# A change to a kernel

A Trainium2 kernel in Tile. Each change is traced through the code before it is run; then its result is given, and at the end why.

## The inputs

From the reference program:

~~~python
D_MODEL = 2048
BATCH = 1
SEQ = 512
DEPTH = 1
CHUNK = 64
GDN_HEAD_DIM = 128
GDN_WIDTH = D_MODEL // 2
GDN_HEADS = GDN_WIDTH // GDN_HEAD_DIM
SC_WIDTH = D_MODEL - GDN_WIDTH
GDN_CONV = 4
SC_CONV = 3
FFN_CONV = 3
N_MEM = 256
XATTN_HEADS = 4
XATTN_HEAD_DIM = D_MODEL // XATTN_HEADS
D_FF = ((8 * D_MODEL // 3 + 255) // 256) * 256
N_MIX_IN = 4 * GDN_WIDTH + 2 * GDN_HEADS + 3 * SC_WIDTH
EPS = 1e-6
kernel_name = 'hybrid_gdn_shortconv_memxattn_convffn'
_drawn_inputs = setup_inputs
def setup_inputs(seed: int = 0) -> dict:
    key = jax.random.key(seed)
    ks = jax.random.split(key, 24)
    L, D = DEPTH, D_MODEL
    out_scale = (3 * DEPTH) ** -0.5
    def normal(k, shape, std):
        return jax.random.normal(k, shape, jnp.float32) * std
    def gain(k, shape):
        return 1.0 + normal(k, shape, 0.02)
    dt = jnp.exp(jax.random.uniform(ks[6], (L, GDN_HEADS), jnp.float32,
                                    math.log(1e-3), math.log(1e-1)))
    return {
        'x': normal(ks[0], (BATCH, SEQ, D), 1.0),
        'mem': normal(ks[1], (BATCH, N_MEM, D), 1.0),
        'mix_norm': gain(ks[2], (L, D)),
        'w_mix_in': normal(ks[3], (L, D, N_MIX_IN), D ** -0.5),
        'gdn_conv': normal(ks[4], (L, GDN_CONV, 3 * GDN_WIDTH), GDN_CONV ** -0.5),
        'gdn_a_log': jnp.log(jax.random.uniform(ks[5], (L, GDN_HEADS), jnp.float32, 1.0, 16.0)),
        'gdn_dt_bias': dt + jnp.log(-jnp.expm1(-dt)),
        'gdn_out_norm': gain(ks[7], (L, GDN_HEAD_DIM)),
        'sc_conv': normal(ks[8], (L, SC_CONV, SC_WIDTH), SC_CONV ** -0.5),
        'w_mix_out': normal(ks[9], (L, D, D), D ** -0.5 * out_scale),
        'xattn_norm': gain(ks[10], (L, D)),
        'mem_norm': gain(ks[11], (L, D)),
        'w_xq': normal(ks[12], (L, D, D), D ** -0.5),
        'w_xk': normal(ks[13], (L, D, D), D ** -0.5),
        'w_xv': normal(ks[14], (L, D, D), D ** -0.5),
        'w_xo': normal(ks[15], (L, D, D), D ** -0.5 * out_scale),
        'ffn_norm': gain(ks[16], (L, D)),
        'w_ffn_up': normal(ks[17], (L, D, 2 * D_FF), D ** -0.5),
        'ffn_conv': normal(ks[18], (L, FFN_CONV, 2 * D_FF), FFN_CONV ** -0.5),
        'w_ffn_down': normal(ks[19], (L, D_FF, D), D_FF ** -0.5 * out_scale),
        'final_norm': gain(ks[20], (D,)),
    }
def setup_inputs(seed=0):
    import zlib
    import numpy as np
    out = dict(_drawn_inputs(seed))
    spreads = {}
    factors = {'mix_norm': 3.627,
     'gdn_out_norm': 24.706,
     'xattn_norm': 8.0,
     'mem_norm': 8.0,
     'ffn_norm': 21.286,
     'final_norm': 8.252}
    for name, (base, spread) in spreads.items():
        noise = np.random.default_rng([zlib.crc32(name.encode()), seed]).standard_normal(out[name].shape)
        drawn = base * np.exp(spread * noise) if base else spread * noise
        out[name] = __import__('jax').numpy.asarray(drawn.astype(out[name].dtype))
    for name, factor in factors.items():
        out[name] = (out[name] * factor).astype(out[name].dtype)
    return out
~~~

## The kernel

This version passes the check below. Parts that the changes do not touch are left out, as marked.

~~~python
from contextlib import ExitStack
import numpy as np
import concourse.bass as bass
import concourse.tile as tile
from concourse import mybir
from concourse._compat import with_exitstack
F32 = mybir.dt.float32
F32R = mybir.dt.float32r
AF = mybir.ActivationFunctionType
ALU = mybir.AluOpType
AX = mybir.AxisListType
P = 128
S = 512
D = 2048
KT = D // P
H = 8
# ... lines 17 to 19 left out
DFF = 5632
NF = DFF // P
# ... lines 22 to 26 left out
B = 32
NB = P // B
G = 2
CB = B // G
# ... lines 31 to 38 left out
M_ID, M_U, M_ADDU, M_STRU, M_BLK = range(5)
NMASK = 5
def masks():
# ... lines 42 to 48 left out
    out[:, M_BLK] = row // B == col // B
    return out
def identities():
    out = np.zeros((P // G, G, CB, B), np.float32)
    for c in range(B):
        out[:, c // CB, c % CB, c] = 1.0
    return out.reshape(P, CB * B)
@with_exitstack
def trunk(ctx: ExitStack, tc: tile.TileContext, g):
    nc = tc.nc
    cpool = ctx.enter_context(tc.tile_pool(name="cpool", bufs=1))
    tp = ctx.enter_context(tc.tile_pool(name="tp", bufs=64))
    wp = ctx.enter_context(tc.tile_pool(name="wp", bufs=3))
    sp = ctx.enter_context(tc.tile_pool(name="sp", bufs=2))
    psm = ctx.enter_context(tc.tile_pool(name="psm", bufs=3, space=bass.MemoryType.PSUM))
    psg = ctx.enter_context(tc.tile_pool(name="psg", bufs=5, space=bass.MemoryType.PSUM))
    dpool = ctx.enter_context(tc.tile_pool(name="dpool", bufs=1, space=bass.MemoryType.DRAM))
# ... lines 66 to 68 left out
    nd_d = [dpool.tile([4, 4, NB, B, B], F32, tag=f"nd_d{i}", name=f"nd_d{i}") for i in range(2)]
    xd_d = [dpool.tile([4, 4, NB, B, B], F32, tag=f"xd_d{i}", name=f"xd_d{i}") for i in range(2)]
# ... lines 71 to 73 left out
    y_d = dpool.tile([H, P, S], F32, tag="y_d", name="y_d")
    x2t_d = dpool.tile([4, P, D], F32, tag="x2t_d", name="x2t_d")
    hf_d = dpool.tile([NF // 2, 7, P, S // 2], F32, tag="hf_d", name="hf_d")
    gc_d = dpool.tile([4, H, P], F32, tag="gc_d", name="gc_d")
    uid = [0]
    def nm(s):
        uid[0] += 1
        return f"{s}_{uid[0]}"
    def T(s, dt=F32):
        return tp.tile([P, S], dt, tag="t", name=nm(s))
    def PM(s="pm"):
        return psm.tile([P, S], F32, tag="pm", name=nm(s))
    def PG(s="pg"):
        return psg.tile([P, S], F32, tag="pg", name=nm(s))
    def v4(ap):
        return ap.rearrange("p (j c) -> p j c", j=4)
# ... lines 90 to 102 left out
    def mrep(i):
        return mk[:, i : i + 1, :].broadcast_to([P, 4, P])
# ... lines 105 to 108 left out
    def wpiece(src):
        st = wp.tile([P, 1024], F32, tag="wst", name=nm("wst"), bufs=WST)
# ... lines 111 to 115 left out
        hi = wp.tile([P, 1024], F32R, tag="whi", name=nm("whi"))
        lo = wp.tile([P, 1024], F32R, tag="wlo", name=nm("wlo"))
        nc.scalar.copy(hi, st)
        nc.vector.tensor_tensor(lo, st, f(hi), op=ALU.subtract)
        return hi, lo
    def split(t, s):
        th, tl = T(s + "h", F32R), T(s + "l", F32R)
        nc.scalar.copy(th, t)
        nc.vector.tensor_tensor(tl, t, f(th), op=ALU.subtract)
        return th, tl
    def mm3(ps, wh, wl, xh, xl, first, last):
        nc.tensor.matmul(ps, wh, xh, start=first, stop=False)
        nc.tensor.matmul(ps, wh, xl, start=False, stop=False)
        nc.tensor.matmul(ps, wl, xh, start=False, stop=last)
    def mm2(ps, wh, wl, x, first, last):
        n = x.shape[1] // 2
        nc.tensor.matmul(ps, wh, x, start=first, stop=False, skip_group_check=True)
        nc.tensor.matmul(ps[:, n:], wl, x[:, :n], start=False, stop=last, skip_group_check=True)
    def mm2s(ps, hi, lo, xs, first, last):
        n = xs[0].shape[1] // 2
        for k, x in enumerate(xs):
            nc.tensor.matmul(ps, hi[:, k * P : (k + 1) * P], x, start=first and k == 0, stop=False, skip_group_check=True)
# ... lines 138 to 152 left out
    def weave(chain, wait):
        chains.append([chain, clock[0] + wait, True])
# ... lines 155 to 167 left out
    def piece():
        while order and len(ahead) < 2:
            ahead.append(wpiece(order.pop(0)))
        return ahead.pop(0)
# ... lines 172 to 177 left out
    def rsqrt_begin(ms, ps, scale, bias):
        n = ms.shape[1]
        y, t = (T(s2)[:, :n] if n >= 256 else sp.tile([P, n], F32, tag=f"rs{n}{s2}", name=nm(s2)) for s2 in ("rsy", "rst"))
        nc.scalar.activation(y, ps, AF.Ln, scale=scale, bias=bias)
        nc.scalar.activation(y, y, AF.Exp, scale=-0.5)
# ... lines 183 to 203 left out
    def add_squares(acc, x, first):
        if first:
# ... lines 206 to 215 left out
    def mem_parts(i):
        for k in range(2):
            mw = T("mw", F32R)
            sl = slice(k * NMEM, (k + 1) * NMEM)
            c = col(C_MEMN + 2 * i + k)
            nc.scalar.activation(mw[:, :NMEM], m2s[i][:, sl], AF.Identity, scale=c)
            nc.vector.scalar_tensor_tensor(mw[:, NMEM:], m2s[i][:, sl], c, f(mw)[:, :NMEM], op0=ALU.mult, op1=ALU.subtract)
            mws.append(mw)
    early, eraw = {}, {}
    def early_load(i, q, c0=0, c1=1024):
        if c0 == 0:
            eraw[q, i] = wp.tile([P, 1024], F32, tag="wst", name=nm("wst"), bufs=WST)
# ... lines 228 to 232 left out
    for _ in range(WARM):
        nc.tensor.matmul(v4(warm), onesr, onesr.unsqueeze(1).broadcast_to([P, 4, P]), start=True, stop=True)
    with tc.manual_schedule(engines={mybir.EngineType.Activation, mybir.EngineType.DVE, mybir.EngineType.SP}):
# ... lines 236 to 253 left out
        nc.scalar.activation(na, col(C_ALOG, 8), AF.Exp)
# ... lines 255 to 258 left out
    def mem_cols():
        psr = PG("psrm")
        for mt in range(2):
            for k in range(2):
                c = slice(k * NMEM + mt * P, k * NMEM + (mt + 1) * P)
# ... lines 264 to 275 left out
    def mem_halves(t):
        th = T("kth", F32R)
        nc.scalar.copy(th[:, :NMEM], t)
        nc.vector.tensor_tensor(th[:, NMEM:], t, f(th)[:, :NMEM], op=ALU.subtract)
# ... lines 280 to 282 left out
    def values(w, then, beside):
        srcs = [w[r, i] for r in range(2, KT) for i in range(2)]
        out, sums, halves_ = [], [], []
        ps = [PG("psk") for _ in range(2)]
        for i in range(2):
            for k in range(8):
                for q in range(2):
                    hi, lo = early[q, 2 * i + k // 4]
                    c = slice(k % 4 * P, (k % 4 + 1) * P)
                    mm2(ps[q], hi[:, c], lo[:, c], mws[8 * i + k], i == 0 and k == 0, i == 1 and k == 7)
        sums += ps
        def finish():
            due = halves_.pop(0) if halves_ else None
            if sums:
                halves_.append(mem_sum(sums.pop(0), False))
            if due is not None:
                out.append(mem_halves(due))
        for j in range(len(srcs)):
# ... lines 301 to 311 left out
            mm2s(ps, *ready.pop(0), mws[8 * i : 8 * i + 8], i == 0, i == 1)
            if i == 1:
                sums.append(ps)
        while sums or halves_:
# ... lines 316 to 329 left out
        nc.vector.tensor_tensor(xacc, xacc, sq, op=ALU.add)
    def mem_squares(i):
        sq = T("sq")
        nc.scalar.activation(sq, m2s[i], AF.Square)
        nc.gpsimd.dma_start(macc, sq, accum_op=ALU.add)
    HK = KT // 2
    S2 = S // 2
    LO, HI = slice(0, S2), slice(S2, S)
    def norm_x(n):
        i = n // 2 + n % 2 * HK
        nc.vector.scalar_tensor_tensor(xts[i], xts[i], col(C_MIXN + i), r0[0], op0=ALU.mult, op1=ALU.mult)
    folds = [(hd, ng, q) for hd in range(XH) for ng in range(4) for q in range(2)]
    fold_w = []
    def fold_pieces(n):
        while len(fold_w) < min(n, len(folds)):
            fold_w.append(wpiece(g["w_xo"][folds[len(fold_w)]]))
    NG = 2 * H
    wba = T("wba").rearrange("p (k n) -> p k n", k=KT)
    nc.vector.memset(wba, 0.0)
    def beside_values(j):
        if j < 6:
            load_x(2 if j else 6)
        elif j == 6:
            nc.sync.dma_start(wba[:, :, 0:NG], g["w_ba"])
        elif j == 20:
            nc.sync.dma_start(mk, g["masks"])
        if 0 < j <= 8:
            squares(2 * j - 2)
# ... lines 358 to 370 stand in the diff
    ident = mk[:, M_ID, :]
    psba = PM("psba")
    def gate_rows(m):
        for n, k in enumerate((2 * m, 2 * m + HK, 2 * m + 1, 2 * m + 1 + HK)):
            nc.tensor.matmul(psba[n * B : (n + 1) * B], wba[:, k], xts[k], start=m == 0, stop=m == 3, skip_group_check=True)
    tt = nc.vector.tensor_tensor
    tbs, uss = [], []
    def open_pool(kept, name, bufs, **more):
        stack = ctx.enter_context(ExitStack())
        kept[:] = [stack, stack.enter_context(tc.tile_pool(name=nm(name), bufs=bufs, **more))]
    def TB(s, dt=F32):
        return tbs[1].tile([P, S], dt, tag="tb", name=nm(s))
    def US(t):
        return uss[1].tile([P, 1024], F32, tag="us", name=nm(t))
    xop = {}
    def operands():
        for r in (1, 2, 3, 4, 5, 6, 7):
            xop[r] = []
    def beside(t):
        o = T("xo", F32R)
        nc.scalar.copy(o[:, LO], t)
        tt(o[:, HI], t, f(o)[:, LO], op=ALU.subtract)
        return o
    def up_prepare(xa, xb):
        xop[1].append(beside(xa[:, LO]))
        xop[2].append(beside(xb[:, LO]))
        xop[3].append(beside(xb[:, HI]))
        tc_, td = TB("tc"), TB("td")
        tt(tc_[:, LO], xa[:, HI], xa[:, LO], op=ALU.subtract)
        tt(tc_[:, HI], xb[:, HI], tc_[:, LO], op=ALU.subtract)
        tt(td[:, LO], xa[:, HI], xb[:, HI], op=ALU.subtract)
        tt(td[:, HI], xb[:, LO], tc_[:, HI], op=ALU.subtract)
        for t, left, right in ((tc_, 5, 6), (td, 7, 4)):
            xop[left].append(beside(t[:, LO]))
            xop[right].append(beside(t[:, HI]))
    def raw(src):
        t = wp.tile([P, 1024], F32, tag="wst", name=nm("wst"), bufs=WST)
        nc.sync.dma_start(t, src)
        return t
    def wsplit(t):
        hi = wp.tile([P, 1024], F32R, tag="whi", name=nm("whi"))
        lo = wp.tile([P, 1024], F32R, tag="wlo", name=nm("wlo"))
        nc.scalar.copy(hi, t)
        tt(lo, t, f(hi), op=ALU.subtract)
        return hi, lo
    def pair_loads(blocks, pos):
        w11, w12, w21, w22 = blocks
        buf = US if pos else lambda t: wp.tile([P, 1024], F32, tag="wst", name=nm(t), bufs=WST)
        s1 = buf("s1")
        if pos == 1:
            nc.gpsimd.dma_start(s1, w21)
        else:
            nc.sync.dma_start(s1, w21)
            nc.gpsimd.dma_start(s1, w22, accum_op=ALU.add)
        a11, a22, a12 = raw(w11), raw(w22), raw(w12)
        if pos == 1:
            return a11, a12, a22, s1, s1
        s3 = buf("s3")
        nc.scalar.activation(s3, a11, AF.Identity, scale=-1.0)
        nc.gpsimd.dma_start(s3, w21, accum_op=ALU.add)
        return a11, a12, a22, s1, s3
    def begin_parts(first):
        a11, a12, a22, s1, s3 = first
        first += [wsplit(a11), wsplit(a12)]
        tt(a11, s1, a11, op=ALU.subtract)
        tt(a12, a12, a11, op=ALU.subtract)
    def begin_products(first):
        px, py = PG("px"), PM("py")
        def some(ps, w, r, low, k0, k1):
            dst, src = (ps[:, HI], LO) if low else (ps, slice(0, S))
            for k in range(k0, k1):
                nc.tensor.matmul(dst, w[low][:, k * P : (k + 1) * P], xop[r][k][:, src], start=low == 0 and k == 0, stop=low == 1 and k == HK - 1, skip_group_check=True)
        bx, by = (px, first[5], 1), (py, first[6], 2)
        for args, low, k0 in ((bx, 0, 0), (bx, 1, 0), (by, 0, 0), (bx, 0, HK - 1), (bx, 1, HK - 1), (by, 1, 0), (by, 0, HK - 1), (by, 1, HK - 1)):
            some(*args, low, k0, HK if k0 else HK - 1)
        first += [px, py]
    def product(ps, w, r, first):
        mm2s(ps, *w, xop[r], first, True)
    def together(t):
        tt(t[:, LO], t[:, LO], t[:, HI], op=ALU.add)
    def quad_left(pos, blocks, first, *between):
        if pos:
            a11, a12, a22, s1, s3 = pair_loads(blocks, pos)
            w1 = wsplit(a11)
            px = PG("px")
            product(px, w1, 1, True)
        else:
            a11, a12, a22, s1, s3, w1, w2, px, py = first
        ga = T("ga")
        nc.scalar.copy(ga, px)
        if pos:
            w2 = wsplit(a12)
            py = PM("py")
            product(py, w2, 2, True)
        between[0]()
        tt(ga, py, ga, op=ALU.add)
        together(ga)
# ... lines 468 to 475 stand in the diff
        else:
            s2 = a11
        product(px, wsplit(s2), 6, False)
        gb = T("gb")
        nc.scalar.copy(gb, px)
        between[2]()
        pz = PG("pz")
        product(pz, wsplit(s1), 5, True)
        ub = T("ub")
# ... lines 485 to 494 stand in the diff
            tt(a12, a12, s2, op=ALU.subtract)
        product(pz, wsplit(a12), 3, False)
        tt(gb, pz, gb, op=ALU.add)
        if whole:
            tt(ga[:, HI], gb[:, LO], gb[:, HI], op=ALU.add)
        else:
            together(gb)
        product(px, wsplit(a22), 4, False)
        ua = T("ua")
        nc.scalar.copy(ua[:, HI], px[:, HI])
        tt(ua[:, LO], px[:, LO], ua[:, HI], op=ALU.add)
        if whole:
            tt(ua[:, HI], ub[:, LO], ub[:, HI], op=ALU.add)
        return ga, gb, ua, ub
    def nothing():
        pass
    quads = []
    for i in range(0, 8, 2):
        quads += [(40 + i, 48 + i, "ch", i), (41 + i, 49 + i, "ch", i + 1), (32 + i, 33 + i, "b", i)]
    for h in range(H):
        quads += [(4 * h, 4 * h + 1, "qk", h), (4 * h + 2, 4 * h + 3, "vz", h)]
    def mix_blocks(pos):
        ta, tb_ = quads[pos][:2]
        return [g["w_mix"][t, q] for t in (ta, tb_) for q in range(2)]
    operands()
    open_pool(tbs, "tb", 8)
    ready_at = (0, 1, 3, 5, 7, 8, 10, 12)
    with tc.manual_schedule(engines={mybir.EngineType.PE}):
        for step in range(4 * XH):
            hd, ng = divmod(step, 4)
            fold_pieces(2 * step + 2)
            if step in (5, 7):
                norm_x(step + 7)
                norm_x(step + 8)
# ... lines 529 to 535 left out
            elif step == 14:
                norm_end(begun, rmem[:, 0])
            if step == 4 * XH - 2:
                fold_pieces(2 * step + 4)
                first = list(pair_loads(mix_blocks(0), 0))
            pss = [PG("psmo") for _ in range(2)]
            for q in range(2):
                hi, lo = fold_w[2 * step + q]
                for mt in range(2):
                    for k in range(2):
# ... lines 546 to 548 left out
                        msl = slice(mt * P, (mt + 1) * P)
                        wsl = slice(k * S, (k + 1) * S)
# ... lines 551 to 553 left out
            if step == 4 * XH - 1:
                begin_parts(first)
            for mt in range(2):
                mt_t = TB("mo")
                nc.scalar.activation(mt_t, pss[mt], AF.Identity, scale=rmc[:, mt : mt + 1])
                nc.scalar.dma_start(mo_d[2 * hd + mt][:, ng * S : (ng + 1) * S], mt_t)
        begin_products(first)
# ... lines 561 to 566 left out
    def gates(ps):
        rows = T("rows")
        nc.scalar.copy(rows, ps)
        yield 0, 1.5
        pst = PG("psbt")
        for j in range(4):
            nc.tensor.transpose(v4(pst)[:, j], v4(rows)[:, j], ident)
        bat = cpool.tile([P, 4, 2 * H], F32, tag="bat", name="bat")
        nc.vector.tensor_reduce(bat, v4(pst).rearrange("p j (q n) -> p j n q", n=B)[:, :, : 2 * H], axis=AX.X, op=ALU.add)
        nc.scalar.activation(beta, bat[:, :, 0:8], AF.Exp, scale=-1.0)
# ... lines 577 to 580 left out
        nc.scalar.activation(tmp1, tmp1, AF.Exp, scale=-1.0)
        nc.scalar.activation(tmp1, tmp1, AF.Ln, bias=1.0)
        nc.vector.scalar_tensor_tensor(gr, gr, 0.0, tmp1, op0=ALU.max, op1=ALU.add)
        nc.vector.scalar_tensor_tensor(gr, gr, -1.0, rep4(na), op0=ALU.mult, op1=ALU.mult)
        yield 0.9, 8.0
# ... lines 586 to 591 left out
        nc.vector.tensor_tensor(kd, gl, gc, op=ALU.subtract)
        nc.scalar.activation(kd, kd, AF.Exp)
        nc.scalar.activation(egl, gl, AF.Exp)
        yield 0.9, 1.5
# ... lines 596 to 600 left out
    def conv(ps, acc, c, taps):
        nc.scalar.activation(acc, ps, AF.Identity, scale=col(c + taps - 1))
        for i in range(1, taps):
            nc.vector.scalar_tensor_tensor(acc[:, i:], ps[:, : S - i], col(c + taps - 1 - i), acc[:, i:], op0=ALU.mult, op1=ALU.add)
    def silu2(src, c):
        acc = T("cv")
        conv(src, acc, c, 4)
        nc.scalar.activation(src, acc, AF.Tanh, scale=0.5)
# ... lines 609 to 613 left out
    def left_tail(kind, i, a, b):
        if kind == "qk":
            keep(0, i, silu2(a, C_GCONV + i * 4))
        elif kind == "vz":
            keep(2, i, silu2(a, C_GCONV + (16 + i) * 4))
        elif kind == "b":
            tt(a, a, sc_y[i], op=ALU.mult)
            nc.scalar.dma_start(ysc_d[i], a)
    def right_tail(kind, i, a, b):
        if kind == "qk":
            keep(1, i, silu2(b, C_GCONV + (8 + i) * 4))
        elif kind == "vz":
            th = T("th")
            nc.scalar.activation(th, b, AF.Tanh, scale=0.5)
            nc.vector.scalar_tensor_tensor(b, th, 1.0, b, op0=ALU.add, op1=ALU.mult)
            keep(3, i, b)
        elif kind == "b":
            tt(b, b, sc_y[i + 1], op=ALU.mult)
            nc.scalar.dma_start(ysc_d[i + 1], b)
        else:
            tt(a, a, b, op=ALU.mult)
            y = sc_y[i] = cpool.tile([P, S], F32, tag="xacc" if i % 2 else "macc", name=nm("ysc"))
            c = C_SCONV + 3 * i
            nc.scalar.activation(y, a, AF.Identity, scale=col(c + 2))
# ... lines 638 to 641 left out
    def run_tails():
        while tails:
            right_tail(*tails.pop())
# ... lines 645 to 653 left out
    def some_parts():
        for i in range(KT // 4):
            mem_parts(i)
    for pos, (_, _, kind, i) in enumerate(quads):
        if pos == 1:
            tbs[0].close()
            open_pool(uss, "us", 4, reuse_waits="tile")
        last = pos == len(quads) - 1
        left = quad_left(pos, mix_blocks(pos) if pos else None, first, nothing, tails_and_mem if last else run_tails, nothing, some_parts if last else nothing)
        ga, _, ua, _ = quad_right(pos, left, True)
        if last:
            for n in range(KT // 4, KT // 2):
                mem_parts(n)
        left_tail(kind, i, ga, ua)
        tails.append((kind, i, ga, ua))
        if pos > 1:
            next(gate_steps, None)
    run_tails()
    uss[0].close()
    dstack = ctx.enter_context(ExitStack())
    dq = dstack.enter_context(tc.tile_pool(name="dq", bufs=8))
    def DQ(s):
        return dq.tile([P, S], F32, tag="dq", name=nm(s))
    def four(ps, lhs, rhs):
        for n in range(4):
            nc.tensor.matmul(v4(ps)[:, n], v4(lhs)[:, n], v4(rhs)[:, n], start=True, stop=True)
    def turn4(ps, t):
# ... lines 681 to 687 stand in the diff
        return d
    def load_decay(hb, j):
        gb = T("gb")
        nc.sync.dma_start(v4(gb), gc_d[j, 4 * hb : 4 * hb + 4, :].unsqueeze(0).broadcast_to([P, 4, P]))
        return gb
    def prepare_chunk(hb, j):
        i = hb, j
        H4 = slice(4 * hb, 4 * hb + 4)
        gb, k, q = load_decay(hb, j), load4("k", 1, hb, j), load4("q", 0, hb, j)
        yield 0, 9.0
        dt = at[i] = DQ("dt")
        for n in range(4):
            nc.vector.scalar_tensor_tensor(v4(dt)[:, n], v4(gb)[:, n], gc[:, j, 4 * hb + n : 4 * hb + n + 1], mk[:, M_ADDU, :], op0=ALU.subtract, op1=ALU.add)
        nc.scalar.activation(dt, dt, AF.Exp)
        pst, psk = PG("pskt"), PG("pskk")
# ... lines 703 to 709 stand in the diff
        nc.vector.tensor_scalar(ss, ss, 4.0 * EPS, None, op0=ALU.add)
        bk[i] = sp.tile([P, 4], F32, tag="bk", name=nm("bk"), bufs=8)
        nc.vector.reciprocal(bk[i], ss)
        nc.vector.tensor_tensor(bk[i], bk[i], beta[:, j, H4], op=ALU.mult)
# ... lines 714 to 722 stand in the diff
        yield 0, 1.5
        psq = PG("pskq")
# ... lines 725 to 740 stand in the diff
            src = nd_d[hb][:, :, :, i * B // 2 : (i + 1) * B // 2, :].rearrange("j n b r c -> (j n b) (r c)")
            nc.sync.dma_start(t, src.unsqueeze(1).broadcast_to([P // G, G, B * B // 2]))
            ab.append(t.rearrange("p (r c) -> p r c", c=B))
        xb = T("xb")
        nc.sync.dma_start(xb, g["idb"])
        x = xb.rearrange("p (c r) -> p c r", c=CB)
        tm = T("tm")
        yield 0, 10.0, 0
        for m in range(B - 1):
            r, n = B - 1 - m, min(m + 1, CB)
            t = tm[:, : r * n].rearrange("p (c i) -> p c i", c=n)
            am = ab[m // (B // 2)][:, m % (B // 2), m + 1 :].unsqueeze(1).broadcast_to([P, n, r])
            nc.vector.tensor_tensor(t, am, x[:, :n, m : m + 1].broadcast_to([P, n, r]), op=ALU.mult)
# ... lines 754 to 760 stand in the diff
        yield 0, 0, 0
    def solve(hb, j):
        i = hb, j
        v = vv[i] = load4("v", 2, hb, j)
        xd = T("xd")[:, : 4 * B].rearrange("p (j r) -> p j r", j=4)
        nc.sync.dma_start(xd, xd_d[hb][j].rearrange("n b c r -> (b c) n r"))
        yield 0, 5.0, 0
        pt[i] = T("pt")
        p_ = v4(pt[i])
        blk = mk[:, M_BLK, :].rearrange("p (b c) -> p b c", c=B).unsqueeze(1).broadcast_to([P, 4, NB, B])
        nc.vector.tensor_tensor(p_.rearrange("p j (b c) -> p j b c", c=B), xd.unsqueeze(2).broadcast_to([P, 4, NB, B]), blk, op=ALU.mult)
        yield 0, 8.0
        psa = PG("psa")
        turn4(psa, pt[i])
        bt = T("bt")
        nc.scalar.copy(bt, psa)
        psv = PG("psvt")
        turn4(psv, v)
        nc.vector.tensor_tensor(v4(v), v4(psv), bc(nk[i], P), op=ALU.mult)
        yield 1.0, 8.0
        gb, k, q = load_decay(hb, j), load4("k", 1, hb, j), load4("q", 0, hb, j)
        for s in (32, 64):
            pairs = [(slice(2 * a * s, (2 * a + 1) * s), slice((2 * a + 1) * s, (2 * a + 2) * s)) for a in range(P // (2 * s))]
            ps1 = PG("ps1")
            ww = T("ww")
            for ev, od in pairs:
                for n in range(4):
                    nc.tensor.matmul(v4(ps1)[od, n, ev], v4(nt[i])[ev, n, od], v4(bt)[ev, n, ev], start=True, stop=True)
            for ev, od in pairs:
                nc.scalar.copy(v4(ww)[od, :, ev], v4(ps1)[od, :, ev])
            yield 0.5, 4.0
            ps2 = PG("ps2")
            for ev, od in pairs:
                for n in range(4):
                    nc.tensor.matmul(v4(ps2)[ev, n, od], v4(ww)[od, n, ev], p_[od, n, od], start=True, stop=True)
            if s == 32:
                ev, od = pairs[0]
                for n in range(4):
                    nc.tensor.matmul(v4(ps2)[od, n, ev], p_[od, n, od], v4(ww)[od, n, ev], start=True, stop=True)
                nc.vector.tensor_tensor(v4(bt)[od, :, ev], v4(bt)[od, :, ev], v4(ps2)[od, :, ev], op=ALU.subtract)
            for ev, od in pairs:
                nc.vector.tensor_tensor(p_[ev, :, od], p_[ev, :, od], v4(ps2)[ev, :, od], op=ALU.subtract)
            yield (0.7, 4.0) if s == 32 else (0.7, 1.0, 0)
        nc.scalar.activation(gb, gb, AF.Exp)
# ... lines 805 to 807 left out
        solved[i] = True
        yield 0, 0, 0
    def recur(hb):
        st = None
        H4 = slice(4 * hb, 4 * hb + 4)
        for j in range(4):
            i = hb, j
            while i not in solved:
                yield 0, 1.0
            r = vv[i]
            if j:
                pr = PG("pr")
                four(pr, ke[i], st)
                nc.vector.tensor_tensor(r, r, pr, op=ALU.subtract)
                yield 0.9, 4.0
            pv = PG("pv")
            four(pv, pt[i], r)
            vn = T("vn")
            nc.vector.tensor_tensor(v4(vn), v4(pv), bc(bk[i], P), op=ALU.mult)
            if 0 < j < 3:
                sn = T("st")
                nc.vector.tensor_tensor(v4(sn), v4(st), bc(egl[:, j, H4], P), op=ALU.mult)
            yield 0.9, 2.5
            pso = PG("pso")
            for n in range(4):
                if j:
                    nc.tensor.matmul(v4(pso)[:, n], v4(st)[:, n], v4(qd[i])[:, n], start=True, stop=False)
                nc.tensor.matmul(v4(pso)[:, n], v4(vn)[:, n], v4(at[i])[:, n], start=j == 0, stop=True)
            if j < 3:
                pss = PG("pss")
                four(pss, kx[i], vn)
                if j:
                    nc.vector.tensor_tensor(sn, sn, pss, op=ALU.add)
                else:
                    sn = T("st")
                    nc.vector.tensor_copy(sn, pss)
                st = sn
            weave(scaled(hb, j, pso), 2.0)
            yield 2.5, 3.0
    def scaled(hb, j, pso):
        q = qq[hb, j]
        s1, o = T("s1"), T("so")
        nc.scalar.activation(s1, pso, AF.Square)
# ... lines 851 to 857 stand in the diff
        psn = PG("psn")
# ... lines 859 to 877 stand in the diff
        return t
    def out_row(n, xs):
        ps = PM("psx1")
        hi, lo = piece()
        for k in range(8):
            mm3(ps, hi[:, k * P : (k + 1) * P], lo[:, k * P : (k + 1) * P], *xs[k], k == 0, k == 7)
            place(0.69)
        return ps
    kts = []
    for n in range(KT):
        ps = PM("psk")
        for i in range(2):
            hi, lo = piece()
            for k in range(8):
                nc.tensor.matmul(ps, hi[:, k * P : (k + 1) * P], mws[8 * i + k], start=i == 0 and k == 0, stop=False, skip_group_check=True)
                place(0.23)
            for k in range(8):
                nc.tensor.matmul(ps[:, NMEM:], lo[:, k * P : (k + 1) * P], mws[8 * i + k][:, :NMEM], start=False, stop=i == 1 and k == 7, skip_group_check=True)
                place(0.12)
        kts.append(mem_out(ps))
    yp, yl = [], []
    for i in range(KT):
        if 8 <= i < 12:
            yl += [loaded(ysc_d[2 * (i - 8) + n]) for n in range(2)]
        if 9 <= i < 13:
            yp += [split(yl[2 * (i - 9) + n], "yp") for n in range(2)]
        for q in range(2):
            hi, lo = piece()
            ps = PM("pswk")
            for hh in range(2):
                dst = ps[:, hh * NMEM : (hh + 1) * NMEM]
                for k in range(4):
                    c = slice(hh * S + k * P, hh * S + (k + 1) * P)
# ... lines 911 to 918 left out
            nc.scalar.activation(wk, ps, AF.Identity, scale=col(C_XN + i))
# ... lines 920 to 930 left out
    yp = [split(loaded(y_d[h]), "yp") for h in range(H)]
# ... lines 932 to 953 left out
    def turn():
        while probs:
            j, gq, pr = probs.pop(0)
            pt4 = PG("ppt")
            for a in range(4):
                nc.tensor.transpose(v4(pt4)[:, a], v4(pr)[:, a], ident)
            for a in range(4):
                dst = slice(j * P, (j + 1) * P)
                nc.scalar.copy(pth[4 * gq + a][:, dst], v4(pt4)[:, a])
                nc.vector.tensor_tensor(ptl[4 * gq + a][:, dst], v4(pt4)[:, a], f(pth[4 * gq + a])[:, dst], op=ALU.subtract)
    for half in range(2):
        for gq in range(2):
            pss = [(PG if gq else PM)("pss") for _ in range(2)]
            for kp in range(KT // 2):
# ... lines 968 to 970 left out
                for tq in range(2):
                    tsl = slice((2 * half + tq) * P, (2 * half + tq + 1) * P)
                    for k in range(2):
                        kk = 2 * kp + k
                        xh, xl = x1p[kk]
                        wsl = slice(k * S, (k + 1) * S)
# ... lines 977 to 981 left out
            for tq in range(2):
                j = 2 * half + tq
                s3 = pss[tq].rearrange("p (h m) -> p h m", h=2)
                mx = sp.tile([P, 2], F32, tag="mx", name=nm("mx"))
                nc.vector.tensor_reduce(mx, s3, axis=AX.X, op=ALU.max)
# ... lines 987 to 989 left out
                sm = sp.tile([P, 2], F32, tag="sm", name=nm("sm"))
                for hh in range(2):
                    nc.scalar.activation(p3[:, hh], s3[:, hh], AF.Exp, bias=mx[:, hh : hh + 1], scale=rs1[:, j : j + 1], accum_out=sm[:, hh : hh + 1])
# ... lines 993 to 1011 left out
    KD = NF // 2
    up_order = [pos // 2 + pos % 2 * KD for pos in range(NF)]
    def up_blocks(pos):
        i = up_order[pos]
        return [g["w_up"][q] for q in ((i, 0), (i, 1), (NF + i, 0), (NF + i, 1))]
    turned = []
    def turn_rest():
        if turned:
            n, x1 = turned.pop()
            psT = PG("psxt")
            for j in range(4):
                nc.tensor.transpose(v4(psT)[:, j], v4(x1)[:, j], ident)
            x2t = cpool.tile([P, S], F32, tag="macc", name=nm("x2t"))
            nc.scalar.copy(x2t, psT)
            nc.scalar.dma_start(x2t_d[:, :, n * P : (n + 1) * P].rearrange("j p c -> p j c"), v4(x2t))
# ... lines 1027 to 1035 left out
    with tc.manual_schedule(engines={mybir.EngineType.PE}):
# ... lines 1037 to 1039 left out
        for idx in range(KT):
# ... lines 1041 to 1044 left out
            if idx == KT - 2:
                first = list(pair_loads(up_blocks(0), 0))
            if idx > 1:
                out_proj(0)
            turn_rest()
            out_proj(1, idx)
            if idx == KT - 1:
                begin_parts(first)
# ... lines 1053 to 1057 left out
            nc.scalar.activation(xs, x1, AF.Identity, scale=col(C_FFNN + n))
# ... lines 1059 to 1061 left out
        begin_products(first)
    A11, NS2, A12 = 2, 3, 5
    phases = ((0, 2), (2, 4), (4, 6), (6, 7))
    slots = [(ph, k, j) for ph in range(3) for k in range(KD) for j in range(2)] + [(3, k, 0) for k in range(KD)]
    store, sums, pieces, fac, fraw, held = {}, {}, {}, {}, {}, {}
# ... lines 1067 to 1082 left out
    def sum_parts(ts):
        hi = wp.tile([P, 1024], F32R, tag="whi", name=nm("whi"))
        lo = wp.tile([P, 1024], F32R, tag="wlo", name=nm("wlo"))
# ... lines 1086 to 1088 left out
        for i, t in enumerate(ts):
            sl = slice(i * n, (i + 1) * n)
            tt(lo[:, sl], t, f(hi)[:, sl], op=ALU.subtract)
        return hi, lo
    def prepare(i):
        if i >= len(slots) or i in sums:
# ... lines 1095 to 1099 left out
        elif ph == 0:
            t = block(0, 1, k)
            store[k] = halves(US("store")) if k >= KD - 4 else [T("store") for _ in range(2)]
            for dst, x, y in zip(store[k], halves(t), halves(held[0])):
                tt(dst, x, y, op=ALU.subtract)
            ts = store[k]
        elif ph == 1 and j == 0:
            held[0] = block(0, 0, k)
            ts = [held[0]]
        elif ph == 1:
            for dst, y in zip(store[k], halves(held[0])):
                tt(dst, dst, y, op=ALU.subtract)
            ts = store[k]
        elif ph == 2 and j == 0:
            ts = [block(1, 0, k)]
        elif ph == 3 and k % 2 == 0:
# ... lines 1116 to 1123 left out
        sums[i] = ts
    def make(i):
        prepare(i)
        prepare(i + 1)
        if i < len(slots) and i not in pieces:
            pieces[i] = sum_parts(sums.pop(i))
    def add_block():
        if adding:
            k = adding.pop(0)
# ... lines 1133 to 1135 left out
    def unit_conv(u, t):
        cv = T("ucv")
        cc = C_FCONV + 3 * t
        nc.scalar.activation(cv, u, AF.Identity, scale=col(cc + 2))
# ... lines 1140 to 1152 left out
    def up_half(pos, uu, gate):
        i, k = up_order[pos], pos // 2
        cv = unit_conv(uu, NF + i)
        if pos % 2 == 0:
            h1[:] = [cpool.tile([P, S], F32, tag="macc", name=nm("h1"))]
# ... lines 1158 to 1160 left out
        tt(gate, gate, cv, op=ALU.mult)
# ... lines 1162 to 1164 left out
    def unit_sums(pos, gate, n):
        k = pos // 2
        a, b = h1[0], gate
        if n == 0:
            s21 = cpool.tile([P, 2, NMEM], F32, tag="rmem", name=nm("s21"))
            s43 = cpool.tile([P, S], F32, tag="xacc", name=nm("s43"))
            sums4[:] = [s21, s43]
            tt(s21[:, 1], a[:, HI], b[:, HI], op=ALU.add)
            tt(s21[:, 0], a[:, LO], s21[:, 1], op=ALU.subtract)
            return
        s21, s43 = sums4
        tt(s43[:, HI], a[:, HI], a[:, LO], op=ALU.subtract)
        tt(s43[:, LO], b[:, LO], s21[:, 0], op=ALU.add)
        nc.scalar.dma_start(hf_d[k, 3:5].rearrange("f p s -> p f s"), s21)
        nc.scalar.dma_start(hf_d[k, 0:2].rearrange("f p s -> p f s"), s43.rearrange("p (f s) -> p f s", f=2))
        nc.scalar.dma_start(hf_d[k, 5:7].rearrange("f p s -> p f s"), b.rearrange("p (f s) -> p f s", f=2))
    held_up = []
    def run_held():
        if held_up:
            pos, ua, ub, gate = held_up.pop()
            if isinstance(gate, tuple):
                gate = gate_half(up_order[pos], normed(*gate, "ug"))
            up_half(pos, normed(ua, ub, "uu"), gate)
    def first_units():
        for k in range(5):
            fac_load(0, k)
    def norm_rest():
        r2[0] = norm_end(r2[0])
    def norm_rows():
        if not r2:
            r2.append(norm_begin([acc2]))
    for i in range(NF):
# ... lines 1197 to 1203 stand in the diff
            held_up.append((i, ua, ub, gate))
            continue
        a12, a22, s2, s3, px, pz, ga, gb, ub = left
        with tc.manual_schedule(engines={mybir.EngineType.Activation, mybir.EngineType.DVE}):
            product(px, wsplit(s3), 7, False)
            tt(a12, a12, s2, op=ALU.subtract)
            product(pz, wsplit(a12), 3, False)
            w4 = wsplit(a22)
            fac_split(0, 0)
            tt(ub, px, ub, op=ALU.add)
            product(px, w4, 4, False)
            make(0)
            tt(gb, pz, gb, op=ALU.add)
            make(1)
            ua = T("ua")
            nc.scalar.copy(ua, px)
            fac_split(0, 1)
    tail = []
    def gate_sum():
        together(gb)
        tail.append(normed(ga, gb, "ug"))
    def up_sum():
        together(ua)
        together(ub)
        tail.append(normed(ua, ub, "uu"))
    def conv_step(c, a=0):
        if not a:
            cv = T("ucv")
            tail.append(cv)
            nc.scalar.activation(cv, tail[-2], AF.Identity, scale=col(c + 2))
# ... lines 1234 to 1238 left out
    last_i = up_order[NF - 1]
    sums2 = []
    later = [gate_sum, lambda: conv_step(C_FCONV + 3 * last_i), lambda: conv_step(C_FCONV + 3 * last_i, 2), gated, up_sum,
             lambda: conv_step(C_FCONV + 3 * (NF + last_i)), lambda: conv_step(C_FCONV + 3 * (NF + last_i), 2),
             lambda: tt(tail[1], tail[1], tail[3], op=ALU.mult)]
    later += [lambda n=n: unit_sums(NF - 1, tail[1], n) for n in range(2)]
# ... lines 1245 to 1250 left out
    def rows(bs, w, xs, off, first, last, only=None):
        hi, lo = w
        xh, xl = xs
        for b in range(4) if only is None else (only,):
            t, ns = b // 2, b % 2
            c = slice(off + t * P, off + (t + 1) * P)
            n = slice(ns * S, (ns + 1) * S)
            mm3_(bs[b], xh[:, c], xl[:, c], hi[:, n], lo[:, n], first, last)
    def mm3_(ps, xh, xl, wh, wl, first, last):
        nc.tensor.matmul(ps, xh, wh, start=first, stop=False)
# ... lines 1261 to 1264 left out
    def square(dst, ss, m):
        nc.scalar.activation(PG("sq"), dst, AF.Square, accum_out=ss[:, m : m + 1])
    def total(ss, n):
        tot, ms, y = (sp.tile([P, n], F32, tag=f"fa{n}{s2}", name=nm(s2)) for s2 in ("tot", "ms2", "fy"))
        nc.vector.tensor_reduce(tot, ss.rearrange("p (j m) -> p j m", j=n), axis=AX.X, op=ALU.add)
        nc.scalar.activation(y, tot, AF.Sqrt, scale=1.0 / D, bias=cst[:, 0:1])
        nc.vector.tensor_scalar(ms, tot, 1.0 / D, EPS, op0=ALU.mult, op1=ALU.add)
        return ms, y
    def refined(ms, y):
        t = sp.tile([P, ms.shape[1]], F32, tag=f"fa{ms.shape[1]}ft", name=nm("ft"))
# ... lines 1275 to 1279 left out
    def factor(ss, n):
        return refined(*total(ss, n))
# ... lines 1282 to 1285 left out
    with tc.manual_schedule(engines={mybir.EngineType.Activation, mybir.EngineType.DVE, mybir.EngineType.Pool, mybir.EngineType.PE}):
        for i, (ph, k, j) in enumerate(slots):
# ... lines 1288 to 1300 left out
            if later and k > 0:
                later.pop(0)()
# ... lines 1303 to 1306 left out
            rows(bs[j], pieces.pop(i), fac[fkey(ph, k)], (k % 2 if ph == 3 else 1 - j if ph == 2 else j) * S2, k == 0, k == KD - 1)
# ... lines 1308 to 1313 left out
            elif ph == 0:
# ... lines 1315 to 1319 left out
            elif ph == 1 and j == 0:
# ... lines 1321 to 1323 left out
            elif ph == 1:
# ... lines 1325 to 1332 left out
            elif ph == 2 and j == 0:
                for q in range(4):
                    tt(c11[q], c11[q], bs[0][q], op=ALU.add)
            elif ph == 2:
                ss01 = sp.tile([P, 8], F32, tag="ss01", name="ss01")
                ss23 = sp.tile([P, 8], F32, tag="ss23", name="ss23")
# ... lines 1339 to 1362 left out
        def last_scaled(q, r, queue):
            o = T("o")
            nc.scalar.activation(o, u2[q], AF.Identity, scale=r)
# ... lines 1366 to 1385 left out
def kernel(**inputs):
# ... lines 1387 to 1399 left out
    w_mix = tiles(np.concatenate(order, axis=1))
# ... lines 1401 to 1404 left out
    cols = np.concatenate(
        [vec(a["mix_norm"][0]), vec(a["xattn_norm"][0]), vec(a["mem_norm"][0]), vec(a["ffn_norm"][0]), vec(a["final_norm"]),
         taps(a["gdn_conv"][0]), taps(a["sc_conv"][0]), taps(a["ffn_conv"][0]), vec(a["gdn_out_norm"][0]),
         np.broadcast_to(a["gdn_a_log"][0], (P, H)), np.broadcast_to(a["gdn_dt_bias"][0], (P, H))], axis=1)
    arrays = {
# ... lines 1410 to 1422 left out
        "w_dn": np.ascontiguousarray(a["w_ffn_down"][0].reshape(NF, P, 2, 1024).transpose(0, 2, 1, 3)),
# ... lines 1424 to 1433 left out
~~~

## The check

Each version is built for the chip and then run in the instruction-level simulator with its race detector on. The run must end, and the outputs must be finite and agree with the reference within bounds. A version can fail by a data race, a semaphore race, a deadlock, NaN or inf, wrong values, a read of memory that it has not written, or a refusal by the build. The simulator fills memory that was never written with NaN and refuses most reads of bytes that still belong to an earlier tile. Tile gives a tile its slot at its first write; tiles of one tag take their slots in the order in which the code first writes them, while other ready work may be reordered; a deadlock over slots is found when the kernel is built.

## Change 1, to the kernel above

~~~diff
--- before.py
+++ after.py
@@ -358,13 +358,13 @@
             squares(2 * j - 1)
         elif 8 < j < 16:
             mem_squares(j - 8)
-        if j == 10:
+        if j == 12:
             r0.append(norm_begin([xacc]))
-        elif j == 12:
+        elif j == 14:
             r0[0] = norm_end(r0[0])
-        elif j > 12 and j < 25:
-            norm_x(j - 13)
-        elif j == 25:
+        elif 14 < j < 27:
+            norm_x(j - 15)
+        elif j == 27:
             mem_cols()
     with tc.manual_schedule(engines={mybir.EngineType.PE, mybir.EngineType.SP, mybir.EngineType.Activation, mybir.EngineType.DVE}):
         vts = values(g["w_xv"], fold_pieces, beside_values)
@@ -468,8 +468,9 @@
         between[1]()
         if pos == 1:
             s1 = US("s1")
-            tt(s1, s3, a22, op=ALU.add)
-            tt(s3, s3, a11, op=ALU.subtract)
+            with tc.issue_after(behind[0].ins):
+                tt(s1, s3, a22, op=ALU.add)
+                tt(s3, s3, a11, op=ALU.subtract)
         if pos:
             s2 = US("s2")
             tt(s2, s1, a11, op=ALU.subtract)
@@ -485,10 +486,11 @@
         nc.scalar.copy(ub, pz)
         between[3]()
         return a12, a22, s2, s3, px, pz, ga, gb, ub
+    behind = []
     def quad_right(pos, left, whole):
         a12, a22, s2, s3, px, pz, ga, gb, ub = left
         product(px, wsplit(s3), 7, False)
-        tt(ub, px, ub, op=ALU.add)
+        behind[:] = [tt(ub, px, ub, op=ALU.add)]
         if not whole:
             together(ub)
         if pos:
@@ -681,7 +683,7 @@
         for n in range(4):
             nc.tensor.transpose(v4(ps)[:, n], v4(t)[:, n], ident)
     kx, nt, at, bk, nk, pt, vv, ke, qd, qq = ({} for _ in range(10))
-    prepared, solved = [0, 0], {}
+    prepared, solved, sums = [0, 0], {}, {}
     def load4(s2, t, hb, j):
         d = T(s2)
         nc.sync.dma_start(v4(d), qkvz_d[t, 4 * hb : 4 * hb + 4, :, j * P : (j + 1) * P].rearrange("h p c -> p h c"))
@@ -703,7 +705,9 @@
         turn4(pst, k)
         four(psk, k, k)
         yield 1.4, 2.5, 0
-        ss = sp.tile([P, 4], F32, tag="ss", name=nm("ss"), bufs=3)
+        if j == 0:
+            sums[hb] = sp.tile([P, 16], F32, tag="ss", name=nm("ss"))
+        ss = sums[hb][:, 4 * j : 4 * j + 4]
         junk = T("junk")
         for n in range(4):
             nc.scalar.activation(v4(junk)[:, n], v4(pst)[:, n], AF.Square, accum_out=ss[:, n : n + 1])
@@ -714,9 +718,6 @@
         kx[i] = T("kx")
         nc.vector.tensor_tensor(v4(kx[i]), v4(pst), bc(kd[:, j, H4], P), op=ALU.mult)
         yield 0, 1.5, 0
-        nk[i] = sp.tile([P, 4], F32, tag="nk", name=nm("nk"), bufs=8)
-        nc.scalar.activation(nk[i], ss, AF.Ln, scale=0.25)
-        nc.scalar.activation(nk[i], nk[i], AF.Exp, scale=0.5)
         nt[i] = T("nt")
         for n in range(4):
             nc.vector.scalar_tensor_tensor(v4(nt[i])[:, n], v4(psk)[:, n], bk[i][:, n : n + 1], v4(dt)[:, n], op0=ALU.mult, op1=ALU.mult)
@@ -725,16 +726,19 @@
         four(psq, k, q)
         yield 0.9, 1.5, 0
         nc.vector.tensor_tensor(dt, psq, dt, op=ALU.mult)
-        nd = T("nd")
-        nc.vector.tensor_tensor(v4(nd), v4(nt[i]), mrep(M_BLK), op=ALU.mult)
-        ndc = T("ndc")[:, : 4 * B].rearrange("p (j c) -> p j c", j=4)
-        nc.vector.tensor_reduce(ndc, v4(nd).rearrange("p j (b c) -> p j c b", c=B), axis=AX.X, op=ALU.add)
-        nc.sync.dma_start(nd_d[hb][j].rearrange("n b r c -> (b r) n c"), ndc)
+        for b in range(NB):
+            d = slice(b * B, (b + 1) * B)
+            nc.gpsimd.dma_start(nd_d[hb][j][:, b].rearrange("n r c -> r n c"), v4(nt[i])[d, :, d])
         prepared[hb] += 1
         yield 0, 0, 0
     def invert(hb):
         while prepared[hb] < 4:
             yield 0, 1.0, 0
+        n16 = sp.tile([P, 16], F32, tag="nk", name=nm("nk"))
+        nc.scalar.activation(n16, sums[hb], AF.Ln, scale=0.25)
+        nc.scalar.activation(n16, n16, AF.Exp, scale=0.5)
+        for j in range(4):
+            nk[hb, j] = n16[:, 4 * j : 4 * j + 4]
         ab = []
         for i in range(2):
             t = T("ab")
@@ -754,7 +758,7 @@
             nc.vector.tensor_tensor(x[:, :n, m + 1 :], x[:, :n, m + 1 :], t, op=ALU.subtract)
             if m % 2:
                 yield 0, 2.75, 0
-        nc.sync.dma_start(xd_d[hb].rearrange("j n b (g c) r -> (j n b g) c r", g=G), x)
+        nc.gpsimd.dma_start(xd_d[hb].rearrange("j n b (g c) r -> (j n b g) c r", g=G), x)
         for j in range(4):
             weave(solve(hb, j), 4.0 + 8.0 * j)
         weave(recur(hb), 30.0)
@@ -851,7 +855,6 @@
         nc.scalar.activation(o, pso, AF.Identity, scale=hgain)
         nc.scalar.activation(q, q, AF.Square, scale=0.128)
         nc.gpsimd.tensor_tensor(s1, s1, q, op=ALU.add)
-        z = load4("z", 3, hb, j)
         yield 0, 4.0, 0
         sh, sl = split(s1, "sn")
         yield 0, 6.0
@@ -859,19 +862,27 @@
         nc.tensor.matmul(psn, onesr, sh, start=True, stop=False)
         nc.tensor.matmul(psn, onesr, sl, start=False, stop=True)
         nc.scalar.activation(s1, psn, AF.Ln, bias=cst[:, 1:2], scale=1.0 / P)
-        nc.scalar.activation(s1, s1, AF.Exp, scale=-0.5)
-        yield 0.5, 2.5, 0
-        nc.vector.tensor_tensor(o, o, s1, op=ALU.mult)
-        nc.gpsimd.tensor_tensor(o, o, z, op=ALU.mult)
-        nc.sync.dma_start(y_d[4 * hb : 4 * hb + 4, :, j * P : (j + 1) * P].rearrange("h p c -> p h c"), v4(o))
+        kept[hb, j] = s1, o
+        yield 0.5, 1.0, 0
+        if j % 2 == 0:
+            return
+        for n in (j - 1, j):
+            s1, o = kept.pop((hb, n))
+            z = load4("z", 3, hb, n)
+            nc.scalar.activation(s1, s1, AF.Exp, scale=-0.5)
+            nc.vector.tensor_tensor(o, o, s1, op=ALU.mult)
+            yield 0, 1.2, 0
+            nc.gpsimd.tensor_tensor(o, o, z, op=ALU.mult)
+            nc.gpsimd.dma_start(y_d[4 * hb : 4 * hb + 4, :, n * P : (n + 1) * P].rearrange("h p c -> p h c"), v4(o))
         yield 0, 0
+    kept = {}
     order += [g["w_xk"][n, i] for n in range(KT) for i in range(2)]
     order += [g["w_xq"][i, q] for i in range(KT) for q in range(2)]
     order += [g["w_mo"][n, 1] for n in range(KT)]
     for hb in range(2):
         for j in range(4):
-            weave(prepare_chunk(hb, j), 4.0 + 10.0 * j + hb * 60.0)
-        weave(invert(hb), 20.0 + hb * 65.0)
+            weave(prepare_chunk(hb, j), 4.0 + 10.0 * j + hb * 75.0)
+        weave(invert(hb), 20.0 + hb * 80.0)
     def loaded(src):
         t = T("yg")
         nc.sync.dma_start(t, src)
@@ -1197,7 +1208,7 @@
         if i == 1:
             tbs[0].close()
             open_pool(uss, "us", 4, reuse_waits="tile")
-        left = quad_left(i, up_blocks(i) if i else None, first, norm_rest if i == 1 else turn_rest, run_held, first_units if i == NF - 1 else nothing, norm_rows)
+        left = quad_left(i, up_blocks(i) if i else None, first, norm_rest if i == 1 else turn_rest, nothing if i == 1 else run_held, first_units if i == NF - 1 else run_held, norm_rows)
         if i < NF - 1:
             ga, gb, ua, ub = quad_right(i, left, False)
             gate = gate_half(up_order[i], normed(ga, gb, "ug")) if i else (ga, gb)
~~~

### Trace

1. The diff, hunk by hunk.
- H1: `beside_values` hooks move from j = 10, 12, 13..24, 25 to j = 12, 14, 15..26, 27; touches `r0`, `xts`, `rmc`/`psrm`.
- H2: the two `tt` at `pos == 1` go under `tc.issue_after(behind[0].ins)`; tag "us" (4 slots), DVE order.
- H3: `behind` records the `tt(ub, px, ub)` of `quad_right`.
- H4, H5: `ss` becomes columns `4j:4j+4` of one [128,16] tile `sums[hb]`, tag "ss", 2 slots.
- H6, H7: per-chunk `nk` removed; `invert` forms `n16`, tag "nk", 2 slots. The masked reduce into `ndc` is replaced by four gpsimd DMAs from `nt` into `nd_d`.
- H8: the `xd_d` store moves to gpsimd.
- H9, H10: in `scaled`, the `z` load, Exp, products and `y_d` store are deferred to odd j through `kept`; stores on gpsimd; tag "t" held longer; weave delays 60→75, 65→80.
- H11: in the FFN loop, `run_held` moves between `between[1]` and `between[2]`.

2. H1. `srcs` has 14 × 2 = 28 entries, so j runs 0..27 and `j == 27` is the last trip. Does every hook still fire? `14 < j < 27` gives `norm_x(0..11)`, the same twelve; 12..15 come from `step in (5, 7)`. `norm_end` at 14 precedes the first `r0[0]` read at 15, and `squares` ends at j = 8. The call of `beside` inside `values` is among the lines left out. `rmc` is read in the fold loop, which follows `values`.

3. H2, H3. At pos 0, `quad_right` fills `behind`; at pos 1 `behind[0]` exists in both loops. The edge points from a later DVE instruction to an earlier one. That earlier `tt(ub, px, ub)` needs only pos-0 work, so no cycle forms. At pos 1, `pair_loads` takes one "us" slot, then `s1` and `s2`: 3 of 4.

4. H4, H5. `sums[hb]` is created at j = 0. Is chunk 0 traced first? Waits are 4, 14, 24, 34 for hb 0 and 79..109 for hb 1, with identical yields, so j = 0 reaches the line first. `accum_out=ss[:, n : n + 1]` writes column 4j+n: j = 0 columns 0..3, j = 3 columns 12..15. All 16 are written and shifted by `4.0 * EPS` before `prepared[hb] += 1`. Two tiles, two slots. Name clash? The trunk-level `sums` is rebound at `store, sums, ... = {}`, after this phase. The code at lines 931 onwards consumes `y_d`, so `invert` has to be traced by then. `values` has its own local `sums`.

5. H7, `n16`. It is read after `prepared[hb] == 4`, and the values match the removed Ln/Exp pair column for column. `nk[hb, j]` is set before `weave(solve(...))`, and `solve` is its only printed reader.

6. H7, block stores. The old path kept, for partition (b, r), the columns of block b. The new DMA reads `v4(nt)[32b:32b+32, :, 32b:32b+32]`, shape [32,4,32], and writes `nd_d[hb][j][:, b]` as r n c, [32,4,32]: the same values. Each element is named once over b = 0..3 and j = 0..3. Each DMA has 128 runs of 128 bytes, SBUF to DRAM, no PSUM, no cast. `invert` loads `nd_d` after all 16 stores are traced, on a pool tile that Tile tracks. H8 changes only the queue: the Trainium skill, DMA: Bandwidth & Descriptors, says that a DMA that reads bytes an earlier DMA writes is not ordered by the same queue, so the order to the `xd` load came from the tracked dependency, which remains.

7. H9, H10. `recur` weaves `scaled(hb, j)` in order of j with equal yields, so `kept[hb, 0]` is set before j = 1 pops it, and likewise 2 before 3. `kept = {}` is bound before any chain runs; the `kept` of `open_pool` is a parameter. The loop rebinds `s1, o` per n and applies Exp, the product, and z of chunk n. All four column ranges of `y_d` are stored. `psn` and `pso` are last read before the deferral, so "pg" pressure does not grow. Tag "t" holds two extra tiles per hb for a while, against `nd`, `ndc` removed and z loaded later. Does the final chain finish before `loaded(y_d[h])`? The chain is longer and hb 1 starts 15 later; the draining lines 920..930 are left out.

8. H11, hooks per trip.
- i = 0: turn_rest, run_held (empty), run_held (empty), norm_rows. Then `held_up` gets (0, ua, ub, (ga, gb)).
- i = 1: norm_rest, nothing, run_held pops entry 0. `normed` follows `norm_end` at `between[0]`.
- i = 2..42: `between[1]` pops, and `between[2]` finds the list empty.
- i = 43: run_held pops 42, then first_units.

Each entry is popped once, in order, before the next append.

9. H11, slots at i = 1. Entry 0 keeps ga, gb, ua, ub of tag "t" alive longer, now overlapping the pos-1 `ga` and `gb`. At `between[1]` the pos-1 `ga` was already live, so the growth is one tile, `gb`. In the FFN phase `xop` holds 7 × 8 = 56 tiles of the 64. At the new call point: 56 + 4 held + `ga`, `gb` = 62. That leaves 2 slots, where the old point left 3.

10. Do 2 slots suffice? The tuple branch calls `normed(ga, gb, "ug")`, `gate_half`, `normed(ua, ub, "uu")` and `up_half`. The name argument suggests a new tile per `normed`, as `T("ucv")` is per conv. "ug" would be tile 63; its inputs ga0 and gb0 are then finished, which frees two. The conv tile, "uu" and the second conv then peak near 56 + 2 + gate + ua0 + ub0 + uu = 62 with `r2` counted apart. If `r2[0]` is a "t" tile (`rsqrt_begin` uses `T` at n ≥ 256), the count is 63 before "ug" and 64 with it. That is the limit and not beyond it, and the write of "ug" depends on no later instruction. The bodies of `normed` and `norm_end` are left out.

11. H11, remaining effects. At i = 1 `between[2]` sits before `pz = PG("pz")`, with `px` live; the printed held code opens no PSUM tile. `h1` takes "macc" after `turn_rest` at i = 0 has traced the last `x2t` store, and the slot is released once that store completes.

12. Weighing. Values, shapes and writers close in steps 4 to 8. The tightest point is the "t" count in step 10, which reaches at most 64 on the printed lines; a slot deadlock there is possible and not shown. The riskiest new access is the `ab` load of `nd_d` behind sixteen gpsimd stores, closed by `while prepared[hb] < 4` together with `prepared[hb] += 1` placed after the stores. The forecast is a pass.

Verdict before the run: it passes the check (chance of passing: 74 in 100).

### Result

The version passed the check. It also gave the right result on a Trainium2 chip.

## Why change 1 passed

A near version deadlocked:

~~~text
DeadlockException: Deadlock detected!
Tile ug_2585_14119 (needed by I-14120, InstTensorTensor from kernel.py::1157) is waiting for a slot of tag 't' of pool 'tp' (bufs=64); all of that tag's slots are held by ga_2543_13876, ga_2572_14041, gb_2548_13908, gb_2580_14094, rsy_2555_13937, ua_2563_14005, ub_2552_13931, ub_2584_14117, xo_2338_12953, xo_2339_12956, xo_2340_12959, xo_2343_12968, xo_2344_12971, xo_2345_12974, xo_2346_12977, xo_2365_13074, xo_2366_13077, xo_2367_13080, xo_2370_13089, xo_2371_13092, xo_2372_13095, xo_2373_13098, xo_2392_13195, xo_2393_13198, xo_2394_13201, xo_2397_13210, xo_2398_13213, xo_2399_13216, xo_2400_ [cut]
[cut]
~~~

From that version to this one:

~~~diff
--- before.py
+++ after.py
@@ -863,10 +863,10 @@
         nc.tensor.matmul(psn, onesr, sl, start=False, stop=True)
         nc.scalar.activation(s1, psn, AF.Ln, bias=cst[:, 1:2], scale=1.0 / P)
-        kept.setdefault(hb, []).append((s1, o))
+        kept[hb, j] = s1, o
         yield 0.5, 1.0, 0
-        if j < 3:
+        if j % 2 == 0:
             return
-        for n in range(4):
-            s1, o = kept[hb][n]
+        for n in (j - 1, j):
+            s1, o = kept.pop((hb, n))
             z = load4("z", 3, hb, n)
             nc.scalar.activation(s1, s1, AF.Exp, scale=-0.5)
@@ -1209,5 +1209,5 @@
             tbs[0].close()
             open_pool(uss, "us", 4, reuse_waits="tile")
-        left = quad_left(i, up_blocks(i) if i else None, first, norm_rest if i == 1 else turn_rest, nothing if i == 1 else run_held, first_units if i == NF - 1 else nothing, run_held if i == 1 else norm_rows)
+        left = quad_left(i, up_blocks(i) if i else None, first, norm_rest if i == 1 else turn_rest, nothing if i == 1 else run_held, first_units if i == NF - 1 else run_held, norm_rows)
         if i < NF - 1:
             ga, gb, ua, ub = quad_right(i, left, False)
~~~

The tightest place is tag "t" of pool `tp` (`bufs=64`) at trip `i == 1` of the FFN loop, where `run_held` calls `normed(*gate, "ug")`. The rule comes from the check's description of Tile and from the message, not from a skill page: a tile takes its slot at its first write, and tiles of one tag are first written in code order.

This version calls `run_held` at `between[2]()`, which stands after `gb = T("gb")` and before `ub = T("ub")`. Live there are 7 × 8 = 56 `xo` tiles, the four held tiles, the new `ga` and `gb`, and `rsy`: 63. `ug` takes slot 64.

The near version passed `run_held if i == 1 else norm_rows` as `between[3]`, after `nc.scalar.copy(ub, pz)`. Its message names eight holders besides `xo`: `ga_2543`, `ga_2572`, `gb_2548`, `gb_2580`, `rsy_2555`, `ua_2563`, `ub_2552` and `ub_2584`. With 56 `xo` tiles (counted from the code, since the list is cut) that is 64, and `ug_2585` waits. The extra holder is the second `ub`. Each holder's last reader is likely the `ug` write itself or lies behind it in the tag's write order, so no slot comes free.

Before the change, the call at `between[1]` preceded `gb` too, leaving 62 live.

The trace in hindsight. The forecast was right. Step 10 decided it: 63 live tiles before "ug", 64 with it.

Step 9 is false: "= 62. That leaves 2 slots, where the old point left 3" omits `rsy`, which the message lists as a "t" holder. The values are 63, one slot, and two at the old point. Step 10 carries the same error in ""ug" would be tile 63", and repaired it only conditionally.

Step 10 guessed at the left-out `normed` and `norm_end`; the message confirms that `ug` is a new "t" tile. Steps 2 and 7 rested on left-out lines (the `beside` call, the chain drain). The pass settles those doubts and the slot doubt of step 12.

To carry over. When a deferred call that writes a new tile moves later in a loop body, count the live tiles of its tag at the new call point, including long-lived helper tiles such as a norm factor, and check that one slot is free for the write that releases the held tiles.
